# A change to a kernel

A Trainium2 kernel in raw Bass. Each change is traced through the code before it is run; then its result is given, and at the end why.

## The inputs

From the reference program:

~~~python
D_MODEL = 1024
BATCH = 1
SEQ = 512
DEPTH = 1
HEAD_DIM = 64
SWA_Q_HEADS = 8
SWA_KV_HEADS = 2
SWA_WINDOW = 128
FOX_HEADS = 8
BLOCK = 128
ROPE_THETA = 10000.0
N_EXPERTS = 32
TOP_K = 4
D_FF_EXPERT = D_MODEL
SWIGLU_LIMIT = 7.0
SWIGLU_ALPHA = 1.702
EPS = 1e-6
NEG = -1e30
ATTN_SCALE = HEAD_DIM ** -0.5
SWA_Q_W = SWA_Q_HEADS * HEAD_DIM
SWA_KV_W = SWA_KV_HEADS * HEAD_DIM
FOX_W = FOX_HEADS * HEAD_DIM
IN_SPLITS = (SWA_Q_W, SWA_KV_W, SWA_KV_W, FOX_W, FOX_W, FOX_W, FOX_HEADS, 2 * D_MODEL)
IN_W = SWA_Q_W + 2 * SWA_KV_W + 3 * FOX_W + FOX_HEADS + 2 * D_MODEL
kernel_name = "hybrid_swa_sink_fox_moe_block"
_drawn_inputs = setup_inputs
def setup_inputs(seed: int = 0) -> dict:
    key = jax.random.key(seed)
    ks = jax.random.split(key, 24)
    f32 = jnp.float32
    def nrm(k, shape, scale):
        return jax.random.normal(k, shape, f32) * scale
    L = DEPTH
    return {
        "x": nrm(ks[0], (BATCH, SEQ, D_MODEL), 1.0),
        "positions": (jnp.arange(SEQ, dtype=jnp.int32)[None, :]
                      + jax.random.randint(ks[1], (BATCH, 1), 0, 4096, dtype=jnp.int32)),
        "norm1_g": 1.0 + nrm(ks[2], (L, D_MODEL), 0.02),
        "w_in": nrm(ks[3], (L, D_MODEL, IN_W), D_MODEL ** -0.5),
        "b_forget": 3.0 + nrm(ks[4], (L, FOX_HEADS), 0.5),
        "b_gate": nrm(ks[5], (L, 2 * D_MODEL), 0.02),
        "q_norm_swa": 1.0 + nrm(ks[6], (L, HEAD_DIM), 0.02),
        "k_norm_swa": 1.0 + nrm(ks[7], (L, HEAD_DIM), 0.02),
        "sinks": nrm(ks[8], (L, SWA_Q_HEADS), 0.5),
        "q_norm_fox": 1.0 + nrm(ks[9], (L, HEAD_DIM), 0.02),
        "k_norm_fox": 1.0 + nrm(ks[10], (L, HEAD_DIM), 0.02),
        "w_o_swa": nrm(ks[11], (L, SWA_Q_W, D_MODEL), SWA_Q_W ** -0.5),
        "w_o_fox": nrm(ks[12], (L, FOX_W, D_MODEL), FOX_W ** -0.5),
        "w_out": nrm(ks[13], (L, D_MODEL, D_MODEL), D_MODEL ** -0.5),
        "norm2_g": 1.0 + nrm(ks[14], (L, D_MODEL), 0.02),
        "w_router": nrm(ks[15], (L, D_MODEL, N_EXPERTS), D_MODEL ** -0.5),
        "b_router": nrm(ks[16], (L, N_EXPERTS), 0.01),
        "w_gate_up": nrm(ks[17], (L, N_EXPERTS, D_MODEL, 2 * D_FF_EXPERT), D_MODEL ** -0.5),
        "b_gate_up": nrm(ks[18], (L, N_EXPERTS, 2 * D_FF_EXPERT), 0.01),
        "w_down": nrm(ks[19], (L, N_EXPERTS, D_FF_EXPERT, D_MODEL), D_FF_EXPERT ** -0.5),
        "b_down": nrm(ks[20], (L, N_EXPERTS, D_MODEL), 0.01),
    }
def setup_inputs(seed=0):
    import zlib
    import numpy as np
    out = dict(_drawn_inputs(seed))
    spreads = {}
    factors = {'b_gate': 4.408,
     'q_norm_swa': 3.457,
     'k_norm_swa': 3.969,
     'sinks': 31.057,
     'k_norm_fox': 3.563,
     'b_gate_up': 8.0,
     'b_down': 8.0}
    for name, (base, spread) in spreads.items():
        noise = np.random.default_rng([zlib.crc32(name.encode()), seed]).standard_normal(out[name].shape)
        drawn = base * np.exp(spread * noise) if base else spread * noise
        out[name] = __import__('jax').numpy.asarray(drawn.astype(out[name].dtype))
    for name, factor in factors.items():
        out[name] = (out[name] * factor).astype(out[name].dtype)
    return out
~~~

## The kernel

This version passes the check below. Parts that the changes do not touch are left out, as marked.

~~~python
from contextlib import ExitStack
import numpy as np
import concourse.bass as bass
from concourse import mybir
F32 = mybir.dt.float32
F32R = mybir.dt.float32r
BF16 = mybir.dt.bfloat16
I32 = mybir.dt.int32
ALU = mybir.AluOpType
ACT = mybir.ActivationFunctionType
AX = mybir.AxisListType
P = 128
# ... lines 13 to 21 left out
GROUP = 32
N_GROUPS = 3
SLOTS = GROUP * N_GROUPS
# ... lines 25 to 29 left out
def bc(ap, axis, n):
    new = ap.unsqueeze(axis)
    shape = list(new.shape)
    shape[axis] = n
    return new.broadcast_to(shape)
def hybrid_block(nc, x, positions, norm1_g, w_in, b_forget, b_gate, q_norm_swa, k_norm_swa, sinks,
# ... lines 36 to 38 left out
    NB, KD = T // P, D // P
# ... lines 40 to 45 left out
    E, F = w_gate_up.shape[1], w_down.shape[2]
# ... lines 47 to 60 left out
    MAX_EXTRA = T * TOP_K // SMALL - 1
    LEVELS = -(-T // SMALL) - 1
    ITEMS = 2 * E + 2
    PAIRS = E // 2 - 1
    MAX_PAIRS = PAIRS + -(-MAX_EXTRA // 2)
# ... lines 66 to 70 left out
    with ExitStack() as ctx:
# ... lines 72 to 82 left out
            def put(self, name, shape, dt=F32):
                size = int(np.prod(shape[1:])) * (2 if dt == BF16 else 4)
                t = nc.alloc_sbuf_tensor_at(name, shape, dt, offset=self.at)
                Region.offset[name] = self.at
                self.at += (size + 31) // 32 * 32
                assert self.at <= self.end, (name, self.at - self.end)
                return t
        def in_place_of(old, name, shape, dt=F32):
            return nc.alloc_sbuf_tensor_at(name, shape, dt, offset=Region.offset[old])
        K = 1024
        stage, hold = Region(48 * K), Region(48 * K)
        xreg, r1, r2, work, const = Region(16 * K), Region(32 * K), Region(36 * K), Region(10 * K), Region(17 * K)
# ... lines 95 to 123 left out
        hT_h = r1.put("hT_h", [P, KD, T], F32R)
        hT_l = r1.put("hT_l", [P, KD, T], F32R)
        r1.rewind()
        oT_h = r1.put("oT_h", [P, KD, T], F32R)
        oT_l = r1.put("oT_l", [P, KD, T], F32R)
        r1.rewind()
        h2T = r1.put("h2T", [P, KD, T])
        h2n = r1.put("h2n", [P, NB, D])
# ... lines 132 to 136 left out
        xg = r2.put("xg", [SLOTS, D])
        xT = r2.put("xT", [P, KD, SLOTS])
        aT = r2.put("aT", [P, KD, SLOTS])
# ... lines 140 to 161 left out
        r_sb = in_place_of("lgT", "r_sb", [P, 4 * P])
        HN = SWA_H + FOX_H
        ident = const.put("ident", [P, P])
        ident_b = const.put("ident_b", [P, P], BF16)
# ... lines 166 to 175 left out
        first_place = const.put("first_place", [P, ITEMS])
        low_place = const.put("low_place", [P, ITEMS])
        end_place = const.put("end_place", [P, ITEMS])
# ... lines 179 to 188 left out
        g2_near = const.put("g2_near", [P, KD])
# ... lines 190 to 217 left out
        b_dn = [in_place_of("upto", "b_dn0", [P, D // 2]), in_place_of("c_rows", "b_dn1", [P, D // 2])]
        gateT = in_place_of("hs_sum", "gateT", [P, P])
        lg = in_place_of("mask_b", "lg", [P, NB, E])
        r_gt = in_place_of("iota_i", "r_gt", [P, NB, E])
        r_eq = in_place_of("g_sw", "r_eq", [P, NB, E])
        r_in = in_place_of("mx", "r_in", [P, NB, E])
        r_ex = in_place_of("den", "r_ex", [P, NB, E])
        put_even, put_even_b = in_place_of("upto", "put_even", [P, T], F32R), in_place_of("c_rows", "put_even_b", [P, T], F32R)
        put_odd = in_place_of("w_rt", "put_odd", [P, T], F32R)
        token_of = in_place_of("lgT", "token_of", [P, T])
# ... lines 228 to 230 left out
        experts = r2.put("experts", [1, ITEMS], I32)
        pairs = r2.put("pairs", [1, 1], I32)
        idx_g = r2.put("idx_g", [SLOTS, 1], I32)
        row_f = r2.put("row_f", [P, 2])
        put_row = r2.put("put_row", [P, 3])
        row_all = r2.put("row_all", [P, ITEMS, 2])
# ... lines 237 to 267 left out
        sel_f = r2.put("sel_f", [P, NB, SLOTS])
# ... lines 269 to 272 left out
        r1.rewind()
        dn_odd0 = r1.put("dn_odd0", [P, 4 * D])
        act_gu = r1.put("act_gu", [P, 2 * KD, SLOTS])
        act_g, act_u = act_gu[:, 0:KD, :], act_gu[:, KD:, :]
        act_s = r1.put("act_s", [P, KD, SLOTS])
        put_last = in_place_of("act_s", "put_last", [P, T], F32R)
        y_last_hi = in_place_of("act_gu", "y_last_hi", [P, D // 2], F32R)
        y_last_lo = nc.alloc_sbuf_tensor_at("y_last_lo", [P, D // 2], F32R, offset=Region.offset["act_gu"] + 2 * K)
        y_last_hi1 = nc.alloc_sbuf_tensor_at("y_last_hi1", [P, D // 2], F32R, offset=Region.offset["act_gu"] + 4 * K)
        y_last_lo1 = in_place_of("xT", "y_last_lo1", [P, D // 2], F32R)
        y_last = ((y_last_hi, y_last_lo), (y_last_hi1, y_last_lo1))
        gate_all = r1.put("gate_all", [P, ITEMS, 2])
        xT_odd = r1.put("xT_odd", [P, KD, 2 * GROUP])
        ps = ctx.enter_context(nc.psum_tensor("ps", [P, 8, 512], F32))
        SUM_STEPS = (1, 3, 5, 6)
        SUM_BANKS = slice(6, 8)
        LAST_BANKS = ((6, 2, 0, 5), (7, 3, 1, 4))
        LAST_BLOCKS = tuple((c, h) for h in (0, 1) for c in range(NB - 1)) + ((NB - 1, 0), (NB - 1, 1))
        BIAS_BANKS = (4, 5, 6, 7)
        xT_a = ps[:, 6, 0:5 * SLOTS].rearrange("p (k s) -> p k s", k=5)
        xT_b = ps[:, 7, 0:3 * SLOTS].rearrange("p (k s) -> p k s", k=3)
        list_v = ps[:, 3, 0:10].rearrange("p (a n) -> p a n", a=2)
# ... lines 295 to 304 left out
        def sem(name):
            return ctx.enter_context(nc.semaphore(name))
# ... lines 307 to 347 left out
        row_sum, gates_step = sem("row_sum"), sem("gates_step")
        sel_ready, list_ps, idx_ready, xg_in = sem("sel_ready"), sem("list_ps"), sem("idx_ready"), sem("xg_in")
        xT_ps, xT_ready = sem("xT_ps"), sem("xT_ready")
        gu_used = [sem(f"gu_used{q}") for q in range(KD // 2)]
        bank_done, gu_out, gu_biased = sem("bank_done"), sem("gu_out"), sem("gu_biased")
        g_ready, u_ready, sig_ready, gs_ready = sem("g_ready"), sem("u_ready"), sem("sig_ready"), sem("gs_ready")
        a_ready = sem("a_ready")
        dn_used = [sem(f"dn_used{j}") for j in (0, 1)]
        y_high, y_kept, put_ready = sem("y_high"), sem("y_kept"), sem("put_ready")
        last_down_done, last_high, last_kept = sem("last_down_done"), sem("last_high"), sem("last_kept")
        sums_ps, sums_added, out_done = sem("sums_ps"), sem("sums_added"), sem("out_done")
# ... lines 359 to 364 stand in the diff
            return 3 * i - i // 2
        def lists_before(i):
            return 2 * i - i // 2
        def counted(per_pair, at, pair):
            return at if pair is None else pair * per_pair + at
        def gu_chunk(k):
# ... lines 371 to 375 left out
        def rows_of(i):
            return xT_odd[:, :, :] if i % 2 else xT[:, :, 0:groups(i) * GROUP]
# ... lines 378 to 386 left out
        def turned(s, j):
            bank = ps[:, QKT_BANK[QKT.index((s, j)) % 4], :].rearrange("p (c n) -> p c n", c=NB)
# ... lines 389 to 418 left out
        def _(sp):
            for c in range(NB):
                sp.dma_start(x_tok[:, c, :], x_v[:, c, :]).then_inc(x_in[c], 16)
            sp.dma_start(bgu_rows[:, :], b_gate_up[0]).then_inc(bgu_in, 16)
            for g in range(G_END):
                if g >= 2:
                    sp.wait_ge(split_lo, g - 1)
                dst, s = st_w[:, g % 2], stage_in[g % 2]
                if g < 2 * N_WIDE:
                    c0 = g // 2 * 2 * GW
                    sp.dma_start(st_w_wide[g % 2], w_in_v[:, g % 2 * KH:(g % 2 + 1) * KH, c0:c0 + 2 * GW]).then_inc(s, 16)
                elif g < G_O:
                    c0 = g * GW if g < G_GATE else GATE + (g - G_GATE) * GW
                    sp.dma_start(dst, w_in_v[:, :, c0:c0 + GW]).then_inc(s, 16)
                elif g < G_OUT:
                    c0 = (g - G_O) * GW
                    sp.dma_start(dst[:, 0:4], w_oa_v[:, :, c0:c0 + GW]).then_inc(s, 16)
                    sp.dma_start(dst[:, 4:8], w_ob_v[:, :, c0:c0 + GW]).then_inc(s, 16)
                else:
                    c0 = (g - G_OUT) * GW
                    sp.dma_start(dst, w_out_v[:, :, c0:c0 + GW]).then_inc(s, 16)
                if g == 1:
                    sp.dma_start(wfl[:, :, 0:HF], w_in_v[:, :, FL:FL + HF]).then_inc(wfl_in, 16)
                    sp.dma_start(bf_bc[:, :], b_forget[0].partition_broadcast(P)).then_inc(small_in, 16)
                    sp.dma_start(sink_bc[:, :], sinks[0].partition_broadcast(P)).then_inc(small_in, 16)
                    sp.dma_start(brt[:, :], b_router[0].partition_broadcast(P)).then_inc(small_in, 16)
                    sp.dma_start(g_sw[:, 0, :], q_norm_swa[0].partition_broadcast(P)).then_inc(small_in, 16)
                    sp.dma_start(g_sw[:, 1, :], k_norm_swa[0].partition_broadcast(P)).then_inc(small_in, 16)
                    sp.dma_start(w_rt[:, :, :], w_router[0].rearrange("(k p) e -> p k e", p=P)).then_inc(small_in, 16)
                    with nc.allow_non_contiguous_dma(reason="a few hundred words onto partitions"):
                        sp.dma_start(pos_i[:, :], positions[0].rearrange("(c p) -> p c", p=P)).then_inc(small_in, 16)
                        for a, w in enumerate((q_norm_fox, k_norm_fox)):
                            for half in (0, 1):
                                sp.dma_start(g_fx[half * HD:(half + 1) * HD, a:a + 1],
                                             w[0].rearrange("(d o) -> d o", o=1)).then_inc(small_in, 16)
                        sp.dma_start(g2_near[:, :].rearrange("p (q a) -> p q a", a=2),
                                     norm2_g[0].rearrange("(q p a) -> p q a", p=P, a=2)).then_inc(small_in, 16)
            def load_gu(e, q):
                src = w_gu_v[e, q] if isinstance(e, int) else w_gu_v[bass.ds(e, 1), q].rearrange("a p n -> (a p) n")
                two = gu_head[:, 2 * q:2 * q + 2, :] if q < 3 else gu_tail[:, :, :]
                sp.dma_start(two.rearrange("p a n -> p (a n)"), src).then_inc(gu_in[q], 16)
            def load_dn(e, i, j):
                src = w_dn_v[e, j] if isinstance(e, int) else w_dn_v[bass.ds(e, 1), j].rearrange("a p n -> (a p) n")
                sp.dma_start(dn_chunk(i, j), src).then_inc(dn_in[i % 2][j], 16)
            sp.wait_ge(m_sum, KD)
            for q in range(3):
                load_gu(0, q)
            for c in range(NB):
                for h in (0, 1):
                    sp.dma_start(b_dn[h][c * E:(c + 1) * E, :], b_down[0][:, h * 512:(h + 1) * 512]).then_inc(b_dn_in, 16)
            sp.wait_ge(split_lo, G_END)
            load_gu(0, 3)
            sp.wait_ge(group_done, G_END)
            for j in (0, 1):
                load_dn(0, 0, j)
            for c in range(NB):
                sp.wait_ge(h2_ready, c + 1)
                sp.dma_start(h2_dram[c * P:(c + 1) * P, :], h2n[:, c, :]).then_inc(h2_stored, 16)
            sp.wait_ge(order_ready, 1)
            e1 = sp.value_load(experts[0:1, 1:2], min_val=0, max_val=E - 1)
            for j in (0, 1):
                load_dn(e1, 1, j)
            def gu_free(q, i, pair=None):
                if q < KD // 2 - 1:
                    sp.wait_ge(gu_used[q], counted(2, i, pair))
                else:
                    sp.wait_ge(bank_done, counted(5, groups_before(i), pair))
# ... lines 486 to 502 stand in the diff
                sp.dma_start(out[0, c * P:(c + 1) * P, cols], x_tok[:, c, cols]).then_inc(out_done, 16)
            sp.wait_ge(out_done, 2 * 16 * NB)
        @block.gpsimd
        def _(pool):
            steps = [0]
            def then(ins):
# ... lines 509 to 515 left out
            g.tensor_copy(ident_b[:, :], ident[:, :]).then_inc(ident_done, 1)
# ... lines 517 to 547 left out
            g.memset(limits[:, 0:E:2], float(T - SLOTS))
# ... lines 549 to 561 left out
            for u in range(BLOCKS):
# ... lines 563 to 565 left out
                g.tensor_copy(rden_wide[:, u % 2], bc(rden[:, 8 * u:8 * u + 8], 2, HD)).then_inc(den_ready, 1)
# ... lines 567 to 575 left out
            def gather(i):
                n = 2 * GROUP if i % 2 else SLOTS
                g.indirect_dma_start(out=xg[0:n, :], out_offset=None, in_=h2_dram[:, :],
                                     in_offset=bass.IndirectOffsetOnAxis(ap=idx_g[0:n, 0:1], axis=0)).then_inc(xg_in, 16)
            def put(table, n):
                g.tensor_scalar(table[:, :], token_of[:, :], put_row[:, n:n + 1], None, ALU.is_equal).then_inc(put_ready, 1)
# ... lines 582 to 585 left out
            pool.wait_ge(x_raw, 2)
            gather(2)
            pool.wait_ge(items_ready, 1)
            n_pairs = pool.value_load(pairs[0:1, 0:1], min_val=PAIRS, max_val=MAX_PAIRS)
# ... lines 590 to 596 left out
            with pool.Fori(0, n_pairs) as pair:
                pool.wait_ge(idx_ready, pair * 2 + 4)
                pool.wait_ge(x_raw, pair * 2 + 3)
# ... lines 600 to 602 left out
                g.tensor_copy(put_row[:, 0:1], row_all[:, bass.ds(pair * 2 + 1, 1), 0:1].rearrange("p a n -> p (a n)"))
                g.tensor_copy(put_row[:, 1:3], row_all[:, bass.ds(pair * 2 + 2, 1), :].rearrange("p a n -> p (a n)")).then_inc(row_copied, 1)
# ... lines 605 to 610 left out
                pool.wait_ge(x_raw, pair * 2 + 4)
                pool.sem_inc(turn, 1)
                gather(2)
            pool.wait_ge(a_ready, n_pairs * 2 + 2)
            pool.wait_ge(put_ready, n_pairs * 3 + 3)
            g.tensor_copy(put_row[:, 0:1], row_all[:, bass.ds(n_pairs * 2 + 1, 1), 0:1].rearrange("p a n -> p (a n)")).then_inc(row_copied, 1)
            pool.wait_ge(row_copied, n_pairs + 1)
# ... lines 618 to 620 left out
        def _(act):
# ... lines 622 to 761 left out
            def sigmoid(i, pair=None):
                s = slice(0, groups(i) * GROUP)
                act.wait_ge(g_ready, counted(2, i + 1, pair))
                if i > 0:
                    act.wait_ge(gs_ready, counted(2, i, pair))
                sc.activation(act_s[:, :, s], act_g[:, :, s], ACT.Sigmoid, scale=ALPHA).then_inc(sig_ready, 1)
            def weigh(i, pair=None):
                col = slice(i, i + 1) if pair is None else bass.ds(pair * 2 + i, 1)
                act.wait_ge(dn_used[1], counted(2, i + 1, pair))
                for a in (0,) if i % 2 else (0, 1):
                    ins = sc.activation(y_hi[i % 2 * 2 + a][:, :], ps[:, 5 - a, :], ACT.Identity,
                                        scale=gate_all[:, col, a:a + 1].rearrange("p a n -> p (a n)"))
# ... lines 774 to 776 left out
            n_pairs = act.value_load(pairs[0:1, 0:1], min_val=PAIRS, max_val=MAX_PAIRS)
            act.wait_ge(put_ready, 1)
            with act.Fori(0, n_pairs) as pair:
# ... lines 780 to 782 left out
            weigh(0, n_pairs)
            sigmoid(1, n_pairs)
            for h in (0, 1):
                act.wait_ge(last_down_done, h + 1)
                sc.activation(y_last[h][0][:, :], ps[:, 5 - h, :], ACT.Identity,
                              scale=gate_all[:, bass.ds(n_pairs * 2 + 1, 1), 0:1].rearrange("p a n -> p (a n)")).then_inc(last_high, 1)
        @block.vector
        def _(dve):
# ... lines 791 to 843 left out
            then(v.tensor_tensor(ang[:, :, :], bc(pos_f[:, :], 2, HD // 2), bc(inv[:, :], 1, NB), ALU.mult))
# ... lines 845 to 857 left out
            then(v.tensor_tensor(fl[:, :, :], ps[:, 6, 0:NB * HF].rearrange("p (c h) -> p c h", c=NB),
                                 bc(bf_bc[:, :], 1, NB), ALU.add))
# ... lines 860 to 863 left out
            for g in range(G_GATE, G_O):
# ... lines 865 to 872 left out
                if c == 1:
# ... lines 874 to 877 left out
                    for a in (0, 1):
                        g1, g2 = bc(g_sw[:, a, 0:H2], 1, NB), bc(g_sw[:, a, H2:HD], 1, NB)
# ... lines 880 to 884 left out
                if 2 <= c < NB + 2:
                    c -= 2
                    dve.wait_ge(hs_rstd, c + 1)
                    v.tensor_tensor(heads_f[c], heads_f[c], bc(hs_r[:, c, SWA_H:HN], 2, HD), ALU.mult)
                    then(v.tensor_tensor(heads_a[c], heads_a[c], bc(hs_r[:, c, 0:SWA_H], 2, HD), ALU.mult))
                    for a, h0, h1 in ((0, 0, HQ), (1, HQ, SWA_H)):
                        n = h1 - h0
                        v.tensor_tensor(rot[:, 0, h0:h1, :], heads_a[c][:, h0:h1, :], bc(rope_c[:, a, c, :], 1, n), ALU.mult)
                        v.tensor_tensor(rot[:, 1, h0:h1, 0:H2], heads_a[c][:, h0:h1, H2:HD],
                                        bc(rope_s[:, a, c, 0:H2], 1, n), ALU.mult)
                        then(v.tensor_tensor(rot[:, 1, h0:h1, H2:HD], heads_a[c][:, h0:h1, 0:H2],
                                             bc(rope_s[:, a, c, H2:HD], 1, n), ALU.mult))
# ... lines 897 to 1009 left out
            v.tensor_scalar(row_tab[:, :, :, 0], bc(zeros[:, :], 1, NB), tok_f[:, 0:1], None, ALU.add)
# ... lines 1011 to 1023 left out
            least = bc(top8[:, :, TOP_K - 1], 2, E)
            v.tensor_tensor(r_ex[:, :, :], lg[:, :, :], bc(top8[:, :, 0], 2, E), ALU.subtract).then_inc(r_shifted, 1)
# ... lines 1026 to 1032 left out
            then(v.tensor_tensor(r_in[:, :, :], r_in[:, :, :], bc(need[:, :], 2, E), ALU.is_le))
# ... lines 1034 to 1046 left out
            def item(i, pair):
                return slice(i, i + 1) if pair is None else bass.ds(pair * 2 + i, 1)
# ... lines 1049 to 1054 left out
            def pick(i, e, pair=None):
                dve.wait_ge(list_ps, counted(2, i, pair))
                v.tensor_copy(row_now[:, :, :], row_tab[:, :, bass.ds(e, 1), :].rearrange("p c a t -> p c (a t)"))
                choose(i, bass.ds(e, 1), pair)
            def keep_gates(i, pair=None):
                n = 1 if i % 2 else 2
                own_gates = gate_all[:, item(i, pair), 0:n].rearrange("p a n -> p (a n)")
                then_gates(v.tensor_reduce(own_gates, list_v[:, 0:n, 2:5], AX.X, ALU.add), i, 1, pair)
                then_gates(v.scalar_tensor_tensor(out=own_gates, in0=place_of[:, 0:n], scalar=low_place[:, item(i, pair)],
                                                  in1=own_gates, op0=ALU.is_ge, op1=ALU.mult), i, 2, pair)
                v.scalar_tensor_tensor(out=own_gates, in0=place_of[:, 0:n], scalar=end_place[:, item(i, pair)],
                                       in1=own_gates, op0=ALU.is_lt, op1=ALU.mult)
            def then_gates(ins, i, step, pair):
                ins.then_inc(gates_step, 1)
                dve.wait_ge(gates_step, counted(4, 2 * i + step, pair))
            def index(i, pair=None):
                n = 1 if i % 2 else 2
                dve.wait_ge(list_ps, counted(2, i + 1, pair))
                if i > 1:
                    dve.wait_ge(xg_in, counted(32, 16 * i - 16, pair))
                v.tensor_reduce(row_f[:, 0:n], list_v[:, 0:n, 0:2], AX.X, ALU.add).then_inc(row_sum, 1)
                dve.wait_ge(row_sum, counted(2, i + 1, pair))
                v.tensor_copy(idx_g[0:2 * GROUP, :], row_f[0:2 * GROUP, 0:1])
                if i % 2 == 0:
# ... lines 1079 to 1086 stand in the diff
                dve.wait_ge(xg_in, counted(32, 16 * i, pair))
                if i > 1:
                    dve.wait_ge(bank_done, counted(5, groups_before(i - 1), pair))
                near = xg[:, :].rearrange("s (k p a) -> s p k a", p=P, a=2)
                for n in range(groups(i)):
                    s = slice(n * GROUP, (n + 1) * GROUP)
                    for q in range(4):
                        r = slice(q * GROUP, (q + 1) * GROUP)
                        ins = v.transpose(turned_rows[r, :, s].rearrange("r (k a) s -> r k a s", a=2),
                                          near[s, r].rearrange("s p k a -> s k a p"))
                ins.then_inc(x_raw, 1)
                dve.wait_ge(x_raw, counted(2, i + 1, pair))
                v.tensor_tensor(turned_rows, turned_rows, bc(g2_near[:, :], 2, groups(i) * GROUP), ALU.mult).then_inc(xT_ready, 1)
            def turn_out(i, pair=None):
                if i > 0:
                    dve.wait_ge(a_ready, counted(2, i, pair))
                for n in range(groups(i)):
                    dve.wait_ge(bank_done, counted(5, groups_before(i) + n + 1, pair))
                    ins = v.transpose(act_gu[:, :, n * GROUP:(n + 1) * GROUP].rearrange("p (b k) s -> p b k s", k=4),
                                      ps[:, n, :].rearrange("p (b r k) -> p b k r", b=4, k=4))
                ins.then_inc(gu_out, 1)
            def activate(i, e, pair=None):
                at = bgu[:, e, :] if isinstance(e, int) else bgu[:, bass.ds(e, 1), :].rearrange("p a j -> p (a j)")
                rows = slice(0, groups(i) * GROUP)
                dve.wait_ge(gu_out, counted(2, i + 1, pair))
                v.tensor_tensor(act_gu[:, :, rows], act_gu[:, :, rows], bc(at, 2, groups(i) * GROUP), ALU.add).then_inc(gu_biased, 1)
                dve.wait_ge(gu_biased, counted(2, i + 1, pair))
                v.tensor_scalar(act_g[:, :, rows], act_g[:, :, rows], LIMIT, None, ALU.min).then_inc(g_ready, 1)
                v.tensor_scalar(act_u[:, :, rows], act_u[:, :, rows], LIMIT, -LIMIT, ALU.min, ALU.max).then_inc(u_ready, 1)
                dve.wait_ge(sig_ready, counted(2, i + 1, pair))
                v.tensor_tensor(act_g[:, :, rows], act_g[:, :, rows], act_s[:, :, rows], ALU.mult).then_inc(gs_ready, 1)
                dve.wait_ge(gs_ready, counted(2, i + 1, pair))
                dve.wait_ge(u_ready, counted(2, i + 1, pair))
                if i > 0:
                    dve.wait_ge(dn_used[1], counted(2, i, pair))
                v.scalar_tensor_tensor(out=aT[:, :, rows], in0=act_u[:, :, rows], scalar=1.0, in1=act_g[:, :, rows],
                                       op0=ALU.add, op1=ALU.mult).then_inc(a_ready, 1)
            def keep_low(i, pair=None):
                col = slice(i, i + 1) if pair is None else bass.ds(pair * 2 + i, 1)
                dve.wait_ge(y_high, counted(2, i + 1, pair))
                for a in (0,) if i % 2 else (0, 1):
                    n = i % 2 * 2 + a
                    ins = v.scalar_tensor_tensor(out=y_lo[n][:, :], in0=ps[:, 5 - a, :],
                                                 scalar=gate_all[:, col, a:a + 1].rearrange("p a n -> p (a n)"),
# ... lines 1131 to 1136 left out
            def add_bias(h):
                for c in range(NB):
                    dve.wait_ge(bdn_ps, h * NB + c + 1)
                    v.tensor_tensor(x_tok[:, c, h * 512:(h + 1) * 512], x_tok[:, c, h * 512:(h + 1) * 512],
                                    ps[:, BIAS_BANKS[c], :], ALU.add).then_inc(bdn_out, 1)
# ... lines 1142 to 1154 left out
            v.tensor_tensor(r_gt[:, :, :], r_ex[:, :, :], bc(zsum[:, :], 2, E), ALU.mult).then_inc(gates_ready, 1)
            index(0)
            dve.wait_ge(gates_ready, 1)
            then(v.tensor_copy(row_tab[:, :, :, 2], r_gt[:, :, :]))
            then(v.tensor_tensor(r_ex[:, :, :], r_gt[:, :, :], row_tab[:, :, :, 2], ALU.subtract))
            then(v.tensor_copy(row_tab[:, :, :, 3], r_ex[:, :, :]))
            v.tensor_tensor(row_tab[:, :, :, 4], r_ex[:, :, :], row_tab[:, :, :, 3], ALU.subtract).then_inc(rows0_ready, 1)
# ... lines 1162 to 1174 stand in the diff
            then(v.tensor_reduce(ext[:, :], over[:, :, :], AX.X, ALU.add))
            then(v.tensor_tensor_scan(ext_in[:, :], ext[:, :], zeros[:, :], 0.0, ALU.add, ALU.add))
            then(v.tensor_tensor(ext_ex[:, :], ext_in[:, :], ext[:, :], ALU.subtract))
            then(v.tensor_scalar(ext_ex[:, :], ext_ex[:, :], float(SMALL), None, ALU.mult))
            v.scalar_tensor_tensor(out=ext_ex[:, :], in0=big_row[:, :], scalar=-1.0 * GROUP, in1=ext_ex[:, :],
                                   op0=ALU.mult, op1=ALU.add)
# ... lines 1181 to 1185 left out
            then(v.tensor_reduce(x_low[:, :], from_own[:, :], AX.X, ALU.add))
            then(v.scalar_tensor_tensor(out=x_low[:, :], in0=number, scalar=float(SMALL), in1=x_low[:, :],
                                        op0=ALU.mult, op1=ALU.subtract))
            then(v.tensor_scalar(x_low[:, :], x_low[:, :], float(SMALL), None, ALU.add))
            then(v.tensor_tensor(x_first[:, :], x_low[:, :], x_limit[:, :], ALU.min))
            v.tensor_tensor(x_low[:, :], x_low[:, :], x_first[:, :], ALU.subtract)
# ... lines 1192 to 1200 stand in the diff
            v.tensor_copy(first_place[:, E:2 * E], extra_ps[:, 1, :])
            v.tensor_copy(low_place[:, E:2 * E], extra_ps[:, 2, :])
            v.tensor_scalar(end_place[:, E:2 * E], extra_ps[:, 2, :], float(SMALL), None, ALU.add)
            then(v.tensor_scalar(past[:, :], iota_f[0:1, 0:E:2], ext_in[0:1, E - 1:E], None, ALU.is_lt))
# ... lines 1205 to 1222 stand in the diff
                    later = dve.value_load(experts[0:1, bass.ds(pair * 2 + (i + 2), 1)], min_val=0, max_val=E - 1)
                    pick(i + 2, later, pair)
                    if i == 2:
                        for c in range(NB):
                            add_sums(c, pair * 4 + (c + 1))
                    turn_out(i, pair)
                    turn_rows(i + 1, pair)
                    index(i + 2, pair)
                    keep_gates(i + 2, pair)
                    activate(i, e, pair)
                    keep_low(i - 1, pair)
            keep_low(0, n_pairs)
            e = dve.value_load(experts[0:1, bass.ds(n_pairs * 2 + 1, 1)], min_val=0, max_val=E - 1)
            turn_out(1, n_pairs)
            activate(1, e, n_pairs)
            def keep_last_low(h):
                dve.wait_ge(last_high, h + 1)
                v.scalar_tensor_tensor(out=y_last[h][1][:, :], in0=ps[:, 5 - h, :],
                                       scalar=gate_all[:, bass.ds(n_pairs * 2 + 1, 1), 0:1].rearrange("p a n -> p (a n)"),
                                       in1=y_last[h][0][:, :].bitcast(F32), op0=ALU.mult, op1=ALU.subtract).then_inc(last_kept, 1)
            def add_last(n, c, h):
                cols = slice(h * 512, (h + 1) * 512)
                dve.wait_ge(sums_ps, n_pairs * 4 + (n + 1))
# ... lines 1246 to 1248 left out
            dve.wait_ge(sums_added, n_pairs * 4 + 1)
# ... lines 1250 to 1252 left out
        def _(pe):
# ... lines 1254 to 1307 left out
            def first_half(x, w, k, first=False):
                for c in range(NB):
                    ins = pe.matmul(ps[:, NB + c, :], x[:, k, c * P:(c + 1) * P], w[0][:, k], start=first, stop=False)
# ... lines 1311 to 1354 left out
            with pe.Fori(0, N_GATE // 2 - 1) as pair:
# ... lines 1356 to 1380 left out
            def pair_scores(p):
# ... lines 1382 to 1388 left out
                for a in (0, 1):
# ... lines 1390 to 1393 left out
                    else:
                        m = mask_b[:, :, :].rearrange("p a k -> p (a k)")[:, 2 * P - w:2 * P]
                        pe.matmul(ps[:, bank, 0:w], ident_b[:, :], m, start=True, stop=False)
# ... lines 1397 to 1408 left out
                if fox:
                    for a in (0, 1):
                        ins = pe.matmul(ps[:, (n + a) % 4, w - P:w], ident_b[:, :], mask_b[:, 1, :], start=False, stop=True)
# ... lines 1412 to 1525 left out
            def keep_warm(n):
                for _ in range(n):
                    pe.matmul(ps[:, 2, :], ones_b[:, :], warm_b[:, :], start=True, stop=True)
            keep_warm(14)
# ... lines 1530 to 1547 left out
            def lists(i, pair=None):
                pe.wait_ge(sel_ready, counted(2, i + 1, pair))
                if i > 0:
                    pe.wait_ge(idx_ready, counted(2, i, pair))
                for a in (0,) if i % 2 else (0, 1):
                    for c in range(NB):
                        ins = pe.matmul(list_v[:, a, :], sel[:, c, a, :], row_now[:, c, :], start=(c == 0), stop=(c == NB - 1))
                ins.then_inc(list_ps, 1)
            def first_rows(ks):
                pe.wait_ge(h2_ready, NB)
                pe.wait_ge(sel_wide, 1)
                for k in ks:
                    dst = xT_a[:, k, :] if k < 5 else xT_b[:, k - 5, :]
                    for c in range(NB):
                        ins = pe.matmul(dst, h2n[:, c, every_second(k)], sel_f[:, c, :], start=(c == 0), stop=(c == NB - 1))
                return ins
# ... lines 1564 to 1578 left out
            def bias_rows(h):
                pe.wait_ge(gateT_ready, 1)
                pe.wait_ge(gates_step, 1)
                pe.wait_ge(b_dn_in, 2 * 16 * NB)
                if h == 1:
                    pe.wait_ge(bdn_out, NB)
# ... lines 1585 to 1595 stand in the diff
                        for j in range(4):
                            ins = pe.matmul(ps[j * GROUP:(j + 1) * GROUP, n, :], rows_of(i)[:, k, n * GROUP:(n + 1) * GROUP],
                                            gu_columns(k, j), start=(k == 0), stop=(k == KD - 1))
                        if k == KD - 1:
                            ins.then_inc(bank_done, 1)
                    if k % 2 and k < KD - 1:
                        ins.then_inc(gu_used[k // 2], 1)
                    if i == 2 and k in SUM_STEPS:
                        pair_sums(SUM_STEPS.index(k), pair)
# ... lines 1605 to 1618 stand in the diff
            def down(i, pair=None):
                pe.wait_ge(a_ready, counted(2, i + 1, pair))
                pe.wait_ge(y_kept, counted(2, i + 1, pair))
                if i == 0:
                    pe.wait_ge(sums_added, counted(4, 1, pair))
                for j in (0, 1):
                    pe.wait_ge(dn_in[i % 2][j], counted(16, i // 2 * 16 + 16, pair))
                    for k in range(4):
                        for u in range(4):
                            ins = pe.matmul(ps[u * GROUP:(u + 1) * GROUP, 5, :],
                                            aT[:, 4 * j + k, u % 2 * GROUP:(u % 2 + 1) * GROUP],
                                            dn_chunk(i, j)[:, k * D + u // 2 * 512:k * D + (u // 2 + 1) * 512],
                                            start=(j == 0 and k == 0), stop=(j == 1 and k == 3))
                    if i % 2 == 0:
                        for k in (0, 2):
                            for u in range(4):
                                ku = k + u % 2
                                ins = pe.matmul(ps[u * GROUP:(u + 1) * GROUP, 4, :], aT[:, 4 * j + ku, 2 * GROUP:],
                                                dn_chunk(i, j)[:, ku * D + u // 2 * 512:ku * D + (u // 2 + 1) * 512],
                                                start=(j == 0 and k == 0), stop=(j == 1 and k == 2))
                    ins.then_inc(dn_used[j], 1)
            keep_warm(7)
            pe.wait_ge(sel_ready, 1)
            for a in (0, 1):
                for c in range(NB):
                    ins = pe.matmul(list_v[:, a, 0:2], sel[:, c, a, :], row_tab[:, c, 0, 0:2], start=(c == 0), stop=(c == NB - 1))
            ins.then_inc(list_ps, 1)
            first_rows(range(1))
            pe.wait_ge(ranked, 1)
            pe.matmul(order_row, tok_f[0:E, 0:1], at_place[:, :], start=True, stop=True)
# ... lines 1649 to 1667 stand in the diff
                    down(i - 1, pair)
            gate_up(1, n_pairs, last=True)
            def begin_sums(c):
                for at, (table, y) in enumerate(((put_odd, 2), (put_even, 0), (put_even_b, 1))):
                    for half in (y_hi[y], y_lo[y]):
                        for h in (0, 1):
# ... lines 1674 to 1681 left out
            pe.wait_ge(y_kept, n_pairs * 2 + 2)
            pe.wait_ge(put_ready, n_pairs * 3 + 3)
            pe.wait_ge(sums_added, n_pairs * 4 + 1)
            for c in range(NB - 1):
                if c == 2:
                    pe.wait_ge(gu_out, n_pairs * 2 + 2)
                begin_sums(c)
            def last_down(h, steps):
                for k2 in steps:
                    if h == 0 and k2 % 2 == 0:
                        pe.wait_ge(dn_in[1][k2 // 2], n_pairs * 16 + 16)
# ... lines 1693 to 1698 left out
            pe.wait_ge(a_ready, n_pairs * 2 + 2)
            last_down(0, range(4)).then_inc(last_down_done, 1)
            last_down(1, range(4)).then_inc(last_down_done, 1)
            pe.wait_ge(put_ready, n_pairs * 3 + 4)
# ... lines 1703 to 1725 left out
~~~

## The check

Each version is built for the chip and then run in the instruction-level simulator with its race detector on. The run must end, and the outputs must be finite and agree with the reference within bounds. A version can fail by a data race, a semaphore race, a deadlock, NaN or inf, wrong values, a read of memory that it has not written, or a refusal by the build. The simulator fills memory that was never written with NaN and refuses most reads of bytes that still belong to an earlier tile.

## Change 1, to the kernel above

~~~diff
--- before.py
+++ after.py
@@ -359,6 +359,7 @@
         row_copied, turn = sem("row_copied"), sem("turn")
         sel_wide = sem("sel_wide")
         x_raw, token_ready = sem("x_raw"), sem("token_ready")
+        rows_half, xT_first = sem("rows_half"), sem("xT_first")
         def groups(i):
             return N_GROUPS - i % 2
         def groups_before(i):
@@ -486,17 +487,20 @@
             for q in range(KD // 2):
                 gu_free(q, 1)
                 load_gu(e1, q)
+            def load_item(e, i, pair):
+                for q in range(KD // 2):
+                    gu_free(q, i, pair)
+                    load_gu(e, q)
+                for j in (0, 1):
+                    sp.wait_ge(dn_used[j], counted(2, i - 1, pair))
+                    load_dn(e, i, j)
+            for i in (2, 3):
+                load_item(sp.value_load(experts[0:1, i:i + 1], min_val=0, max_val=E - 1), i, 0)
             sp.wait_ge(items_ready, 1)
             n_pairs = sp.value_load(pairs[0:1, 0:1], min_val=PAIRS, max_val=MAX_PAIRS)
-            with sp.Fori(0, n_pairs) as pair:
+            with sp.Fori(1, n_pairs) as pair:
                 for i in (2, 3):
-                    e = sp.value_load(experts[0:1, bass.ds(pair * 2 + i, 1)], min_val=0, max_val=E - 1)
-                    for q in range(KD // 2):
-                        gu_free(q, i, pair)
-                        load_gu(e, q)
-                    for j in (0, 1):
-                        sp.wait_ge(dn_used[j], counted(2, i - 1, pair))
-                        load_dn(e, i, j)
+                    load_item(sp.value_load(experts[0:1, bass.ds(pair * 2 + i, 1)], min_val=0, max_val=E - 1), i, pair)
             for n, (c, h) in enumerate(LAST_BLOCKS):
                 sp.wait_ge(sums_added, n_pairs * 4 + (n + 2))
                 cols = slice(h * 512, (h + 1) * 512)
@@ -1079,8 +1083,10 @@
                     v.tensor_copy(idx_g[2 * GROUP:SLOTS, :], row_f[2 * GROUP:SLOTS, 1:2])
                 v.tensor_copy(row_all[:, item(i, pair), 0:n].rearrange("p a n -> p (a n)"), row_f[:, 0:n]).then_inc(idx_ready, 1)
             def move_first_rows():
+                dve.wait_ge(rows_half, 1)
+                v.tensor_tensor(xT[:, 0:5, :], xT_a, bc(g2_near[:, 0:5], 2, SLOTS), ALU.mult).then_inc(xT_first, 1)
+            def move_other_rows():
                 dve.wait_ge(x_raw, 1)
-                v.tensor_tensor(xT[:, 0:5, :], xT_a, bc(g2_near[:, 0:5], 2, SLOTS), ALU.mult)
                 v.tensor_tensor(xT[:, 5:KD, :], xT_b, bc(g2_near[:, 5:KD], 2, SLOTS), ALU.mult).then_inc(xT_ready, 1)
             def turn_rows(i, pair=None):
                 turned_rows = rows_of(i)
@@ -1162,13 +1168,15 @@
             dve.wait_ge(order_ps, 1)
             v.tensor_copy(experts[:, 0:E], order_row).then_inc(order_ready, 1)
             v.tensor_copy(big_row[:, :], big_ps)
-            move_first_rows()
             dve.wait_ge(gates0_ps, 1)
             dve.wait_ge(h2_stored, 16 * NB)
             keep_gates(0)
             dve.wait_ge(order_ready, 1)
             e = dve.value_load(experts[0:1, 1:2], min_val=0, max_val=E - 1)
             pick(1, e)
+            move_first_rows()
+            index(1)
+            keep_gates(1)
             then(v.scalar_tensor_tensor(out=cnt[:, :], in0=big_row[:, :], scalar=-1.0 * GROUP, in1=cnt[:, :],
                                         op0=ALU.mult, op1=ALU.add))
             then(v.tensor_tensor(over[:, :, :], bc(cnt[:, :], 2, LEVELS), bc(levels[:, :], 1, E), ALU.is_gt))
@@ -1192,9 +1200,14 @@
             then(v.tensor_scalar(x_past[:, :], x_expert[:, :], E - 0.5, 2.0 * T, ALU.is_ge, ALU.mult))
             then(v.tensor_tensor(x_low[:, :], x_low[:, :], x_past[:, :], ALU.max))
             v.tensor_scalar(x_expert[:, :], x_expert[:, :], E - 1.0, None, ALU.min).then_inc(extra_ready, 1)
-            index(1)
-            keep_gates(1)
-            add_bias(0)
+            move_other_rows()
+            e = dve.value_load(experts[0:1, 2:3], min_val=0, max_val=E - 1)
+            pick(2, e)
+            turn_rows(1)
+            turn_out(0)
+            index(2)
+            keep_gates(2)
+            activate(0, 0)
             dve.wait_ge(extra_ps_done, 1)
             v.memset(experts[:, 2 * E:ITEMS], 0)
             v.tensor_copy(experts[:, E:2 * E], extra_ps[0:1, 0, :])
@@ -1205,18 +1218,12 @@
             then(v.tensor_reduce(pairs_f[:, :], past[:, :], AX.X, ALU.add))
             v.tensor_scalar(pairs[:, :], pairs_f[:, :], float(PAIRS), None, ALU.add).then_inc(items_ready, 1)
             dve.wait_ge(items_ready, 1)
-            e = dve.value_load(experts[0:1, 2:3], min_val=0, max_val=E - 1)
-            pick(2, e)
-            turn_rows(1)
-            turn_out(0)
-            index(2)
-            keep_gates(2)
-            activate(0, 0)
+            n_pairs = dve.value_load(pairs[0:1, 0:1], min_val=PAIRS, max_val=MAX_PAIRS)
+            add_bias(0)
             add_bias(1)
             dve.wait_ge(bdn_out, 8)
             dve.sem_inc(y_kept, 1)
             dve.sem_inc(sums_added, 1)
-            n_pairs = dve.value_load(pairs[0:1, 0:1], min_val=PAIRS, max_val=MAX_PAIRS)
             with dve.Fori(0, n_pairs) as pair:
                 for i in (1, 2):
                     e = dve.value_load(experts[0:1, bass.ds(pair * 2 + i, 1)], min_val=0, max_val=E - 1)
@@ -1585,11 +1592,16 @@
                 for c in range(NB):
                     pe.matmul(ps[:, BIAS_BANKS[c], :], gateT[c * E:(c + 1) * E, :], b_dn[h][c * E:(c + 1) * E, :],
                               start=True, stop=True).then_inc(bdn_ps, 1)
-            def gate_up(i, pair=None, last=False):
-                pe.wait_ge(xT_ready, counted(2, i + 1, pair))
+            def gate_up(i, pair=None, first=False, last=False):
+                if i == 0:
+                    pe.wait_ge(xT_first, 1)
+                else:
+                    pe.wait_ge(xT_ready, counted(2, i + 1, pair))
                 if i > 0:
                     pe.wait_ge(gu_out, counted(2, i, pair))
                 for k in range(KD):
+                    if i == 0 and k == 5:
+                        pe.wait_ge(xT_ready, 1)
                     if k % 2 == 0:
                         pe.wait_ge(gu_in[k // 2], counted(32, i * 16 + 16, pair))
                     for n in range(groups(i)):
@@ -1605,14 +1617,15 @@
                     if last and k == 3:
                         down(0, pair)
                     if i == 0 and k == 1:
-                        lists(1)
-                    if i == 0 and k in (2, 5):
-                        bias_rows(k // 4)
-                    if i == 0 and k == 3:
+                        first_rows(range(6, KD)).then_inc(x_raw, 1)
+                    if first and k == 3:
                         extras()
+                        bias_rows(0)
+                    if first and k == 5:
+                        bias_rows(1)
             def extras():
                 pe.wait_ge(extra_ready, 1)
-                pe.wait_ge(gates_step, 3)
+                pe.wait_ge(gates_step, 5)
                 for a, col in enumerate((x_expert, x_first, x_low)):
                     ins = pe.matmul(extra_ps[:, a, :], col[:, :].broadcast_to([E, P]), eyes[0:E, :], start=True, stop=True)
                 ins.then_inc(extra_ps_done, 1)
@@ -1649,19 +1662,27 @@
             pe.matmul(big_ps, big_col[:, :].broadcast_to([E, P]), eyes[0:E, :], start=True, stop=True).then_inc(order_ps, 1)
             pe.wait_ge(gates_ready, 1)
             pe.transpose(ps[:, 5, 0:P], r_gt[:, :, :].rearrange("p c e -> p (c e)"), ident[:, :]).then_inc(gateT_ps, 1)
-            first_rows(range(1, KD)).then_inc(x_raw, 1)
+            first_rows(range(1, 3))
             pe.wait_ge(rows0_ready, 1)
             pe.wait_ge(idx_ready, 1)
             for a in (0, 1):
                 for c in range(NB):
                     ins = pe.matmul(list_v[:, a, 2:5], sel[:, c, a, :], row_tab[:, c, 0, 2:5], start=(c == 0), stop=(c == NB - 1))
             ins.then_inc(gates0_ps, 1)
-            keep_warm(6)
+            first_rows(range(3, 5)).then_inc(rows_half, 1)
+            first_rows(range(5, 6))
+            lists(1)
             gate_up(0)
             lists(2)
+            gate_up(1, 0, first=True)
+            down(0, 0)
+            lists(3, 0)
+            gate_up(2, 0)
+            lists(4, 0)
+            down(1, 0)
             pe.wait_ge(items_ready, 1)
             n_pairs = pe.value_load(pairs[0:1, 0:1], min_val=PAIRS, max_val=MAX_PAIRS)
-            with pe.Fori(0, n_pairs) as pair:
+            with pe.Fori(1, n_pairs) as pair:
                 for i in (1, 2):
                     gate_up(i, pair)
                     lists(i + 2, pair)
~~~

### Trace

1. The diff, hunk by hunk.
 - Semaphores: `rows_half` and `xT_first` are added.
 - SP: `load_item` is factored out. Items 2 and 3 are loaded before `items_ready`, and the loop starts at 1.
 - `move_first_rows` is split. The bank 6 half (`xT[:, 0:5]`) waits `rows_half`. The bank 7 half becomes `move_other_rows`, on `x_raw` 1 and incrementing `xT_ready`.
 - DVE: the move leaves its place before `keep_gates(0)` and goes after `pick(1)`. `index(1)` and `keep_gates(1)` come earlier.
 - DVE: `pick(2)` through `activate(0, 0)` move ahead of the `extra_ps_done` wait. `add_bias(0)` and the `n_pairs` load come later.
 - PE `gate_up`: item 0 waits `xT_first`, then `xT_ready` at k = 5. `first_rows(6, 7)` sits at k = 1. Extras and bias rows move to item 1, and the `gates_step` wait becomes 5.
 - PE prologue: `first_rows` is cut into 1–2, 3–4, 5 and 6–7, around the gate lists and `lists(1)`. `keep_warm(6)` goes. Pair 0 is peeled and the loop starts at 1.

2. SP, items 2 and 3. `gu_free(q, 2, 0)` waits `gu_used[q]` 2, or `bank_done` `groups_before(2)` = 6 − 1 = 5. Item 0 gives 3 and item 1 gives 2, so 5 is reached at the end of `gate_up(1, 0)`. Item 3 needs 9 − 1 = 8, reached by `gate_up(2, 0)`. `dn_used[j]` needs 1 and 2, from `down(0, 0)` and `down(1, 0)`. All of these are issued before PE's `items_ready` wait. Experts 2 and 3 lie in `experts[:, 0:E]`, covered by SP's earlier `sp.wait_ge(order_ready, 1)`. PAIRS = 15, so peeling one pair is always valid.

3. Do the moved waits close a cycle? `lists(1)` needs `sel_ready` 2, from `pick(1)`, which needs only `list_ps` 1. `move_first_rows` needs `rows_half`, issued before `lists(1)`. `index(1)` needs `list_ps` 2, from `lists(1)`. `gate_up(0)` then needs `xT_first`, already passed on DVE. At k = 5 it needs `move_other_rows`, whose `x_raw` 1 comes at k = 1 on PE. `lists(2)` needs `pick(2)` and `idx_ready` 2, and both are reachable. No cycle here.

4. Extras at item 1, k = 3: `extra_ready` is incremented before `move_other_rows`. `gates_step` counts 2 per `keep_gates`, so 5 is the reduce of `keep_gates(2)`, which itself needs `lists(2)`, issued before `gate_up(1, 0)`. DVE then waits `extra_ps_done` after `activate(0, 0)`, whose sigmoid is ACT's work on `g_ready`. `bias_rows(1)` needs `bdn_out` 4, from `add_bias(0)`, which follows `items_ready`. `down(0, 0)` needs `y_kept` 1 and `sums_added` 1, the two `sem_inc` after `add_bias(1)`. The chain runs forward.

5. PSUM banks. `move_first_rows` reads bank 6 while PE writes bank 7 (`first_rows(5)` and later, since `k - 5` selects `xT_b`): different banks. `move_other_rows` reads bank 7 after `x_raw` 1, which is on the last matmul of k = 7. Matmuls complete in program order per the Trainium skill's TensorE page, so k = 5 and 6 are in as well. `bias_rows(0)` overwrites banks 6 and 7 only after `gate_up(0)` passed `xT_ready` at k = 5, which closes that reuse. `lists(1)` overwrites bank 3 only after `pick(1)`, behind the awaited reduce of `keep_gates(0)`.

6. The removed order: the old `move_first_rows` waited `x_raw` 1, meaning all of `first_rows`, before `keep_gates(0)`. What did that protect? `first_rows` reads `h2n`. `keep_gates(0)` writes `gate_all`, which is put in `r1` after a rewind, as `h2n` was. The byte sum follows.
 - `h2T` is 8·512·4 = 16384 B, so `h2n` starts at 16384 and runs 16384 B. One row block is 4096 B.
 - After the rewind: `dn_odd0` 4·1024·4 = 16384 B; `act_gu` 16·96·4 = 6144 B; `act_s` 8·96·4 = 3072 B.
 - `gate_all` therefore starts 9216 B into `h2n`, which is 2·4096 + 1024: block c = 2, column 256.
 `gate_all[:, 0, 0:2]` is thus `h2n[:, 2, 256:258]`. The retained `dve.wait_ge(h2_stored, 16 * NB)` just before `keep_gates(0)` guards the DMA's reading of the same bytes and agrees with this sum.

7. Which k read columns 256 and 257? The definition of `every_second` is left out. Its layout must match `near = xg[...].rearrange("s (k p a) -> s p k a", p=P, a=2)` and `g2_near` filled by `(q p a)`: column 256q + 2p + a goes to row block 2q + a. Column 256 belongs to k = 2 and column 257 to k = 3, both with p = 0.

8. Is k = 3 read before the gates are written? The new PE order is `first_rows(range(1, 3))`, the gate list with `.then_inc(gates0_ps, 1)`, then `first_rows(range(3, 5)).then_inc(rows_half, 1)`. So k = 2 precedes `gates0_ps` and k = 3 follows it. DVE does `dve.wait_ge(gates0_ps, 1)`, `dve.wait_ge(h2_stored, 16 * NB)`, `keep_gates(0)`. For i = 0, n = 2, and the reduce, then both `scalar_tensor_tensor`, write `gate_all[:, 0, 0:2]`, column 257 included. The `rows_half` wait comes only after `pick(1)`. Nothing orders PE's read of `h2n[:, 2, ...]` for k = 3 with those three writes. The Trainium skill's architecture overview says the engines run in parallel and synchronise only through semaphores, so this is a data race on SBUF.

9. Could a hidden line separate the ranges? `rewind()` takes no argument in any printed call and precedes `h2T` as well as `dn_odd0`. The puts between `dn_odd0` and `gate_all` are all printed, and 16384 + 6144 + 3072 lies inside the 32 KiB region. A wait inside `first_rows` is only on `h2_ready` and `sel_wide`, both satisfied earlier. The overlap stands.

10. Other `r1` aliases. `keep_gates(1)` has n = 1 and writes column 258, of k = 2, already read. `xT_odd` starts at 9216 + 544 = 9760, and `turn_rows(1)` follows `move_other_rows`, hence `x_raw` 1. `act_gu` is written by `turn_out(0)` after `bank_done` 1, behind k = 7. These are ordered.

11. `gather(1)` now starts beside the `cnt`/`over` arithmetic. Where those temporaries lie is left out, so nothing is concluded.

12. Weighing: the semaphore counts and banks hold. The certain fault is step 8, a write of `gate_all` item 0 against the matmul read of `h2n` for k = 3, unordered on every schedule. If the gate lands first, token features of item 0 would also be wrong, but the race detector should report the pair first. Forecast: a data race.

Verdict before the run: it fails with a data race (chance of passing: 5 in 100).

### Result

The version read memory that it had not written, or went out of bounds.

~~~text
RuntimeError: Attempt to read data for sbuf tensor h2n_73 (id: 30) accessed memory that's potentially conflicting with
  - gate_all_215 (line 85, 
~~~

## Trying a fix

Step 8 found it: the refused read is of `h2n_73` (id 30), and `gate_all_215`, whose line 85 is the allocation in `put` (the text is cut there), holds the overlapping bytes. Matmuls for k = 3 must precede `gates0_ps`, while `rows_half` stays on k = 4.

~~~diff
--- before.py
+++ after.py
@@ -1663,5 +1663,5 @@
             pe.wait_ge(gates_ready, 1)
             pe.transpose(ps[:, 5, 0:P], r_gt[:, :, :].rearrange("p c e -> p (c e)"), ident[:, :]).then_inc(gateT_ps, 1)
-            first_rows(range(1, 3))
+            first_rows(range(1, 4))
             pe.wait_ge(rows0_ready, 1)
             pe.wait_ge(idx_ready, 1)
@@ -1670,5 +1670,5 @@
                     ins = pe.matmul(list_v[:, a, 2:5], sel[:, c, a, :], row_tab[:, c, 0, 2:5], start=(c == 0), stop=(c == NB - 1))
             ins.then_inc(gates0_ps, 1)
-            first_rows(range(3, 5)).then_inc(rows_half, 1)
+            first_rows(range(4, 5)).then_inc(rows_half, 1)
             first_rows(range(5, 6))
             lists(1)
~~~

`gate_all` spans columns 256 to 387 of block 2 of `h2n`, likely read by k = 2 and k = 3 alone. Both now complete before `gates0_ps`, and k = 4 to 7 start at column 512. Counts and banks stay as they were. The remaining risk is a second fault in left-out lines: temporaries that `gather(1)` may overwrite, or ACT waiting `items_ready` before its first sigmoid. A pass is more likely than not. Chance of passing: 72 in 100.

The patched version passed the check.

The run confirms the forecast pass; the patched version was not run on a chip. The patch cures the fault: the k = 3 reads complete before `gates0_ps`. The first try's "must precede `gates0_ps`" is too strong: `dve.wait_ge(rows_half, 1)` before `keep_gates(0)` would also order them. Given up is issuing the gate lists ahead of k = 3. Which columns k = 3 reads rests on left-out `every_second`, as "likely" admits.

## Why change 1 failed

The deciding rule is the one that the message shows: the simulator refuses most reads through an old tensor's name of bytes that a tensor laid over it has since written.

Before the change, `first_rows(range(1, KD)).then_inc(x_raw, 1)` stood ahead of the gate matmuls, and `move_first_rows` waited for `x_raw` before `keep_gates(0)`.

A chip could be harmed too: engines synchronise only through semaphores, says the Trainium skill's overview, so the matmul could read gates as token features (not run).

The trace in hindsight. The forecast named the wrong kind of failure, though it rightly expected one. Steps 6 to 8 reached the cause, and their numbers recount.

Step 12 chose the wrong failure: "the race detector should report the pair first". It assumed that this unordered pair would be reported as a race before any other check met it. The two accesses go through different tensors laid over the same bytes by `r1.rewind()`, and the check states that the simulator refuses most reads of bytes that still belong to an earlier tile. The trace set down both names without testing which check would meet them.

Step 12's "should" was therefore unsupported; the missing order in step 8 stands, and the patched version, which supplies that order, passed. Step 1 is loose where it says that the `n_pairs` load comes later: it stands after the `extra_ps_done` wait, but the diff moves it up, from behind `add_bias(1)` to ahead of `add_bias(0)`. No second fault was named, and none showed in the run.

To carry over. When a change moves reads of an old tensor past the signal that lets a new tensor be written over the same bytes, add up the overlap, then ask whether the simulator refuses the late read through the old name before naming it a race.
